# A change to a kernel

A Trainium2 kernel in raw Bass. Each change is traced through the code before it is run; then its result is given, and at the end why.

## The inputs

From the reference program:

~~~python
D_MODEL = 1024
BATCH = 1
SEQ = 512
DEPTH = 1
GLA_HEADS = 4
GLA_DK = D_MODEL // 2 // GLA_HEADS
GLA_DV = D_MODEL // GLA_HEADS
GLA_QK_W = GLA_HEADS * GLA_DK
GLA_V_W = GLA_HEADS * GLA_DV
GLA_GATE_RANK = 16
GLA_GATE_NORMALIZER = 16.0
GLA_LOG_GATE_MIN = -0.5
GLA_CHUNK = 64
SWA_HEADS = 8
SWA_KV_HEADS = 2
SWA_HEAD_DIM = 128
SWA_Q_W = SWA_HEADS * SWA_HEAD_DIM
SWA_KV_W = SWA_KV_HEADS * SWA_HEAD_DIM
SWA_WINDOW = 128
SWA_BLOCK = 128
ROPE_THETA = 10000.0
D_FF = -(-8 * D_MODEL // (3 * 256)) * 256
NORM_EPS = 1e-6
IN_SPLITS = (GLA_QK_W, GLA_QK_W, GLA_V_W, GLA_V_W, GLA_GATE_RANK, GLA_GATE_RANK,
             SWA_Q_W, SWA_KV_W, SWA_KV_W, D_MODEL, D_MODEL)
D_IN = sum(IN_SPLITS)
MEM_LEN = 256
DA_HEADS = 8
DA_HEAD_DIM = 64
DA_QK = DA_HEADS * 2 * DA_HEAD_DIM
DA_V = DA_HEADS * 2 * DA_HEAD_DIM
Q_BLOCK = 128
SSD_EXPAND = 2
SSD_INNER = SSD_EXPAND * D_MODEL
SSD_HEAD_DIM = 64
SSD_HEADS = SSD_INNER // SSD_HEAD_DIM
SSD_GROUPS = 4
SSD_STATE = 128
def setup_inputs(seed=0):
    out = dict(first_inputs(seed))
    for name, value in second_inputs(seed + 1).items():
        if name != "x":
            out[name + "_2"] = value
    return out
def setup_inputs(seed=0):
    import zlib
    import numpy as np
    out = dict(_drawn_inputs(seed))
    spreads = {}
    factors = {'gla_gate_bias_fwd': 8.0,
     'gla_gate_bias_bwd': 8.0,
     'gla_out_norm_g': 5.75,
     'swa_q_norm_g': 8.0,
     'swa_k_norm_g': 8.0,
     'swa_sinks': 8.0,
     'norm_ffn_g': 2.925,
     'ffn1_pre_g_2': 4.055,
     'ffn1_post_g_2': 5.74,
     'mix_pre_g_2': 2.84,
     'mix_post_g_2': 4.493,
     'b_gate_2': 8.0,
     'da_lambda_q1_2': 4.701,
     'da_lambda_k1_2': 8.0,
     'da_subln_g_2': 20.886,
     'ssd_conv_b_2': 4.117,
     'ssd_norm_g_2': 15.7,
     'xa_pre_g_2': 5.467,
     'xa_post_g_2': 25.931,
     'mem_norm_g_2': 3.531,
     'ffn2_pre_g_2': 40.06,
     'ffn2_post_g_2': 200.0,
     'ssd_D_2': 8.0}
    for name, (base, spread) in spreads.items():
        noise = np.random.default_rng([zlib.crc32(name.encode()), seed]).standard_normal(out[name].shape)
        drawn = base * np.exp(spread * noise) if base else spread * noise
        out[name] = __import__('jax').numpy.asarray(drawn.astype(out[name].dtype))
    for name, factor in factors.items():
        out[name] = (out[name] * factor).astype(out[name].dtype)
    return out
~~~

## The kernel

This version passes the check below. Parts that the changes do not touch are left out, as marked.

~~~python
from collections import namedtuple
from contextlib import ExitStack
import numpy as np
import concourse.bass as bass
from concourse import mybir
F32 = mybir.dt.float32
F32R = mybir.dt.float32r
ACT = mybir.ActivationFunctionType
ALU = mybir.AluOpType
AX = mybir.AxisListType.X
P = 128
S = 512
# ... lines 13 to 24 left out
SSD_GROUPS, SSD_HEADS, SSD_P, SSD_STATE = 4, 32, 64, 128
# ... lines 26 to 48 left out
def alloc(nc, ctx, c):
# ... lines 50 to 65 left out
    c.hi_done = ctx.enter_context(nc.semaphore("w_hi_done"))
    c.lo_done = ctx.enter_context(nc.semaphore("w_lo_done"))
# ... lines 68 to 90 left out
def stream_loads(c, sp, stream, following, after=None):
# ... lines 92 to 181 left out
    sem = lambda name: held.enter_context(c.nc.semaphore(tag + name))
# ... lines 183 to 196 left out
        sb, ps, sem = local(c, ctx)
# ... lines 198 to 239 left out
        sem, sb = local(c, ctx)[2], local(c, room)[0]
# ... lines 241 to 284 left out
        sb, ps, sem = local(c, ctx)
# ... lines 286 to 308 left out
        sb, ps, sem = local(c, ctx)
# ... lines 310 to 327 left out
def trunk_programs(c, ctx, room, merged, merged_done, streams, following, gains, parts, y, root_x, banks, lam, dead):
# ... lines 329 to 336 left out
    sem, sb = local(c, ctx)[2], local(c, room)[0]
# ... lines 338 to 507 left out
    def vector(dve):
        def pair(i, n, units, gain):
            for t in range(2):
# ... lines 511 to 517 left out
                dve.sem_inc(root.x_done, 1)
                split_lo(c, dve, i, last)
                root.split_lo(dve, 2 * i + t, KC * n, gain)
        def gate_up(i, f):
# ... lines 522 to 525 left out
            dve.sem_inc(c.acc_free[0], 1)
# ... lines 527 to 581 left out
def front_programs(c, ctx, phase, inputs, gate_inputs, y_hi, y_lo):
    sb, ps, sem = local(c, ctx)
# ... lines 584 to 607 left out
    low_done, lr_done, z_done, clamped, softplus, gated, cum_done = (
# ... lines 609 to 612 left out
    kv_done, states, out_done, squared, total, rstd_done, y_done, y_hi_done, y_lo_done, chain, log_done = (
# ... lines 614 to 620 left out
    def y_split_hi(act, i):
        for e in range(2):
            act.wait_ge(y_done, 2 * i + e + 1)
# ... lines 624 to 651 left out
    def tensor(pe):
# ... lines 653 to 679 left out
        def gate_z(i):
# ... lines 681 to 685 left out
            for d in range(2):
                pe.matmul(b[(0 if i == 0 else 2) + d][:], ups[32 * d:32 * d + 16, i * P:(i + 1) * P], lr[32 * d:32 * d + 16, :],
                          start=True, stop=True).then_inc(z_done, 1)
        def score(i):
            pe.wait_ge(ready, 6 * (i + 1))
            if i > 0:
                pe.wait_ge(y_done, 2 * i)
# ... lines 693 to 784 left out
    def scalar(act):
# ... lines 786 to 837 left out
        def output_gate(i, e):
            wait_tile(c, act, 0, 6 * i + 4 + e)
            if e == 0:
                act.wait_ge(y_done, 2 * i)
            act.activation(gate[:, e, :], c.acc[e][:], ACT.Silu).then_inc(c.acc_free[e], 1)
            wait_evacuated(c, act, 0, 6 * i + 4 + e)
            act.sem_inc(gate_done, 1)
# ... lines 845 to 917 left out
    def vector(dve):
# ... lines 919 to 949 left out
        def rooted(to, k, scale=1.0):
            wait_tile(c, dve, 0, k)
            return dve.scalar_tensor_tensor(to, c.acc[k % 2][:], scale, rstd0[:], ALU.mult, ALU.mult).then_inc(c.acc_free[k % 2], 1)
        def clamp(i):
            if i >= 2:
                dve.wait_ge(exps, 4 * (i - 1))
            for d, bias in enumerate(("gla_gate_bias_fwd", "gla_gate_bias_bwd")):
                dve.wait_ge(z_done, 2 * i + d + 1)
# ... lines 958 to 1006 left out
        def normed_output(i):
            dve.wait_ge(rstd_done, i + 1)
            dve.wait_ge(gate_done, 2 * i + 2)
            for e in range(2):
                chained(dve.scalar_tensor_tensor(y[:, e, :], b[e][:], vec(c, "gla_out_norm_g", e), rstd[:],
                                                 ALU.mult, ALU.mult))
                dve.tensor_tensor(y[:, e, :], y[:, e, :], gate[:, e, :], ALU.mult).then_inc(y_done, 1)
# ... lines 1014 to 1016 left out
        for bank in range(2):
            dve.sem_inc(c.acc_free[bank], 1)
# ... lines 1019 to 1065 left out
        dve.sem_inc(gate_raw, 1)
# ... lines 1067 to 1074 left out
        dve.sem_inc(gate_raw, 1)
# ... lines 1076 to 1104 left out
class Attention:
    def __init__(self, c, ctx, keys, maps, dv, scale, bias, turns=2, places=None, banks=None):
        sb, ps, sem = local(c, ctx)
# ... lines 1108 to 1129 left out
    def start_pe(self, pe):
        pe.sem_inc(self.turned, 2 * NT)
        pe.sem_inc(self.outs, self.dv)
    def start_dve(self, dve):
        dve.sem_inc(self.read, 2)
        dve.sem_inc(self.y_free, self.dv)
    def start_act(self, act):
        act.sem_inc(self.pt_done, self.turns)
# ... lines 1138 to 1149 left out
    def maxima(self, dve, g, par, floor=3e38):
        dve.wait_ge(self.turned, (g + 1) * NT)
        for n in range(NT):
            count = self.keys[n][1] * P
            for m in range(self.maps):
                j = n * self.maps + m
                dve.wait_ge(self.scored, g * self.n + j + 1)
                dve.sem_inc(self.seen, 1)
# ... lines 1158 to 1196 left out
class GatedTiles:
    def __init__(self, c, ctx, y, out):
        sb, ps, sem = local(c, ctx)
# ... lines 1200 to 1212 left out
    def argument(self, dve, i, u, g):
# ... lines 1214 to 1218 left out
        dve.sem_inc(self.args, 1)
# ... lines 1220 to 1230 left out
def swa_programs(c, ctx, phase, y_hi, y_lo, tables, y_gla, part, linear):
    sb, ps, sem = local(c, ctx)
# ... lines 1233 to 1254 left out
        for to, src in zip((bias, cos, sin), tables):
# ... lines 1256 to 1310 left out
    def scalar(act):
# ... lines 1312 to 1314 left out
        act.sem_inc(mixed_free, 1)
# ... lines 1316 to 1446 left out
def mix_programs(c, ctx, phase, y, attended, before, out_hi, out_lo):
    sb, ps, sem = local(c, ctx)
    last_head, finish_hi, finish_lo, y_done = attended
# ... lines 1450 to 1454 left out
    def tensor(pe):
        enter(c, phase)
        multiply_tile(c, pe, 0, 0, 0, [(c.h_hi, c.h_lo)], between=last_head(pe, SWA_KV - 1))
        multiply_tile(c, pe, 0, 1, 1, [y], norm=Ready(y_done, 1))
# ... lines 1459 to 1498 left out
GH = SSD_HEADS // SSD_GROUPS
# ... lines 1500 to 1503 left out
        sb, ps, sem = local(c, ctx)
# ... lines 1505 to 1516 left out
        for to, src in zip((self.keep, self.last), self.sources):
# ... lines 1518 to 1563 left out
        to = (self.x, self.e)[n]
# ... lines 1565 to 1602 left out
def branch_programs(c, ctx, stream, following, places, y_hi, y_lo, causal, gain, part, steps, root_x, banks, lam, first_units, x_root):
    phase = (stream, following, c.unit, c.tile)
    c.unit, c.tile = c.unit + stream.n, c.tile + stream.tiles
    sb, ps, sem = local(c, ctx)
# ... lines 1607 to 1617 left out
    v_turned, squared, total, rstd_done, y_done, hi_done, lo_done, chain, scaled, v_done = (
# ... lines 1619 to 1726 left out
    def scalar(act):
        enter(c, phase)
        def take_v_tok(g):
# ... lines 1730 to 1732 left out
            act.sem_inc(v_done, 1)
# ... lines 1734 to 1741 left out
        def y_split(g):
            act.wait_ge(y_done, g + 1)
# ... lines 1744 to 1798 left out
    def vector(dve):
# ... lines 1800 to 1834 left out
        def normed_output(g):
# ... lines 1836 to 1841 left out
            dve.sem_inc(y_done, 1)
# ... lines 1843 to 1853 left out
        for g in range(H):
# ... lines 1855 to 1877 left out
            if g == STEPS_BEHIND:
                for n in range(2):
# ... lines 1880 to 1883 left out
                    dve.sem_inc(steps.halved, 1)
# ... lines 1885 to 1906 left out
        dve.wait_ge(gated, KC)
    return Programs(sync, tensor, scalar, vector, gpsimd)
def middle_block(c, ctx, front, swa, mix, merged, merged_done, streams, s_branch, following, gains, parts, part, places, causal, steps):
    sb, ps, sem = local(c, ctx)
    root_x = sb("root_x", [P, S])
    banks = [ps(f"bank{n}") for n in range(6)]
    lam = LambdaTerms(c, ctx, banks[5])
    sb("before_y", [P, LINE])
    dead, c.dead = c.dead, range(c.dead.stop, lam.products.num)
    with ExitStack() as room:
        trunk, first_units, x_root = trunk_programs(c, ctx, room, merged, merged_done, streams, s_branch, gains, parts, part, root_x, banks, lam, dead)
    y_hi, y_lo = (sb(name, [P, KC, S], F32R) for name in ("y_da_hi", "y_da_lo"))
    branch = branch_programs(c, ctx, s_branch, following, places, y_hi, y_lo, causal, gains[3], part, steps, root_x, banks,
                             lam, first_units, x_root)
    c.dead = range(c.dead.start, sem("end").num)
    end = c.unit, c.tile
    block = ctx.enter_context(c.nc.Block())
    @block.sync
    def _(sp):
        front.sync(sp)
        swa.sync(sp)
        mix.sync(sp)
        trunk.sync(sp)
        branch.sync(sp)
    @block.tensor
    def _(pe):
        front.tensor(pe)
        swa.tensor(pe)
        mix.tensor(pe)
        trunk.tensor(pe)
        branch.tensor(pe)
    @block.scalar
    def _(act):
        front.scalar(act)
        swa.scalar(act)
        mix.scalar(act)
        trunk.scalar(act)
        branch.scalar(act)
    @block.vector
    def _(dve):
        front.vector(dve)
        swa.vector(dve)
        mix.vector(dve)
        trunk.vector(dve)
        branch.vector(dve)
    @block.gpsimd
    def _(pool):
        trunk.gpsimd(pool)
    c.unit, c.tile = end
def scan_units(a):
    order = [(n, g) for g in range(SSD_GROUPS) for n in ("b", "c", *(f"{n}{j}" for j in range(GH // 2) for n in "xz"))]
    index = {"b": 0, "c": 1, **{f"x{j}": 2 + j for j in range(4)}, **{f"z{j}": 6 + j for j in range(4)}}
    units = [(KC, lambda i, n=n, g=g: a["w_ssd"][g, index[n]]) for n, g in order]
    units += [(KC, lambda i, g=g: a["w_ssd_out"][g, 0]) for g in range(KC)]
    return units, {u: k for k, u in enumerate(order + [("gate", g) for g in range(KC)])}
EARLY = 6
HID = 110976
EARLY_AT = 209536
PLACES = {"y_ssd_lo": HID + 2560, "y_ssd_early": EARLY_AT, "heads_hi": HID, "heads_lo": HID + 16384, "keys": HID + 32768, "v_tok": HID + 40960, "v": HID + 49152,
          "q": HID + 53248, "s0": HID + 61440, "s1": HID + 65536, "mem_h_hi": HID + 69632, "mem_h_lo": HID + 77824,
          "pt": HID + 86016}
@programs
def scan_programs(c, ctx, phase, places, tok, scratch, part, y_out, gates, y_split):
    sb, ps, sem = local(c, ctx)
    GP, G = GH // 2, SSD_GROUPS
    u, conv = sb("conv_in", [P, 2, LINE + S]), sb("conv", [P, 2, S])
    xs, zs = sb("xs", [P, 2, S]), sb("z_silu", [P, 2, S])
    b_, c_, b_tok = sb("b", [P, S]), sb("c", [P, S]), sb("b_tok", [P, NT, P])
    cb, decay, m = sb("cb", [P, NT, P]), sb("decay", [P, 2, S]), sb("m", [P, 2, S])
    xdt, xend, state = sb("x_dt", [P, NT, P]), sb("x_to_end", [P, 3, P]), sb("state", [P, 3, P])
    moved, pair_decay, sq, rstd = sb("moved", [P, S]), sb("pair_decay", [P, S]), sb("sq", [P, S]), sb("rstd", [P, S])
    mask = sb("mask", [P, P])
    rows, pair_rows = sb("rows", [P, 2, 2, S]), sb("pair_rows", [P, 2, S])
    y_low, early = y_split
    early_hi, early_lo = sem("early_hi"), sem("early_lo")
    px, pst, pb, pn, pd, po = (ps(n) for n in ("px", "pst", "pb", "pn", "pd", "po"))
    mask_in, padded, rows_in = sem("mask_in"), sem("padded"), [sem("rows0"), sem("rows1")]
    taken, convolved, chain, silued, z_done = sem("taken"), sem("conv"), sem("chain"), sem("silu"), sem("z_silu")
    b_turned, b_tok_done, cb_raw, cb_done = sem("b_turned"), sem("b_tok"), sem("cb_raw"), sem("cb")
    turned, x_dt, x_end, state_raw, states = sem("x_turned"), sem("x_dt"), sem("x_end"), sem("state_raw"), sem("states")
    cut_done, decayed, pair_decayed, weighed = sem("cut"), sem("decay"), sem("pair_decay"), sem("m")
    off_done, diag_done, moved_done, skip_done, joined, y_done = (
        sem("off"), sem("diag"), sem("moved"), sem("skip"), sem("joined"), sem("y"))
    squared, total, log_done, rstd_done, y_out_done = sem("squared"), sem("total"), sem("log"), sem("rstd"), sem("y_out")
    squares, summed = c.ssq, sem("summed")
    at = lambda t: slice(t * P, (t + 1) * P)
    CONV = ["b", "c"] + [f"x{j}" for j in range(GP)]
    small = lambda name, n: c.small[:, SMALL[name][0] + n:SMALL[name][0] + n + 1]
    by_head = lambda ap: ap.rearrange("p t (h d) -> p t h d", h=2)
    rate = lambda i, j, kind, n: tok[:, i, kind, 0:n, 2 * j:2 * j + 2].unsqueeze(3).to_broadcast([P, n, 2, SSD_P])
    def sync(sp):
        enter(c, phase)
        def load_rows(p):
            s, (i, j) = p % 2, divmod(p, GP)
            sp.dma_start(rows[:, s], scratch[i, j].unsqueeze(0).to_broadcast([P, 2, S])).then_inc(rows_in[s], 16)
            for h in range(2):
                sp.dma_start(pair_rows[64 * h:64 * h + 64, s, :],
                             scratch[i, j, h].unsqueeze(0).to_broadcast([64, S])).then_inc(rows_in[s], 16)
        behind = {places[f"x{j + 1}", i] if j + 1 < GP else places["b", i + 1]: GP * i + j
                  for i in range(G) for j in range(GP) if GP * i + j + 2 < GP * G}
        n = c.stream.n
        for k in range(n):
            ahead, unit = (c.stream, k + 2) if k + 2 < n else (c.following, k + 2 - n)
            chunks, src = ahead.units[unit]
            load_unit(c, sp, k % 2, chunks, src(0), 2 * (c.unit + k) + 1, c.stream.units[k][0])
            if k == 1:
                sp.dma_start(mask[:], c.fwd_mask).then_inc(mask_in, 16)
                load_rows(0)
                load_rows(1)
            if k in behind:
                sp.wait_ge(pair_decayed, behind[k] + 1)
                load_rows(behind[k] + 2)
    def tensor(pe):
        enter(c, phase)
        def unit(name, i, between=None):
            k = places[name, i]
            multiply_tile(c, pe, 0, k, k, [(c.h_hi, c.h_lo)], between=between)
        def turn_b(i):
            pe.wait_ge(silued, 6 * i + 1)
            if i > 0:
                pe.wait_ge(cb_done, i)
            for t in range(NT):
                mm = pe.transpose(pb[:, at(t)], b_[:, at(t)], c.ident[:])
            mm.then_inc(b_turned, 1)
        def c_by_b(i):
            pe.wait_ge(silued, 6 * i + 2)
            pe.wait_ge(b_tok_done, i + 1)
            for t in range(NT):
                mm = pe.matmul(pb[:, at(t)], b_[:, at(t)], c_[:, at(t)], start=True, stop=True)
            mm.then_inc(cb_raw, 1)
        def turn_x(p):
            i, j = divmod(p, GP)
            pe.wait_ge(silued, 6 * i + 3 + j)
            if p > 0:
                pe.wait_ge(x_dt, p)
            for t in range(NT):
                mm = pe.transpose(px[:, at(t)], xs[:, j % 2, at(t)], c.ident[:])
            mm.then_inc(turned, 1)
        def make_states(p):
            pe.wait_ge(x_end, p + 1)
            if p > 0:
                pe.wait_ge(states, 5 * p)
            for t in range(3):
                mm = pe.matmul(pst[:, at(t)], b_tok[:, t, :], xend[:, t, :], start=True, stop=True)
            mm.then_inc(state_raw, 1)
        def outputs(p):
            pe.wait_ge(states, 5 * (p + 1))
            if p > 0:
                pe.wait_ge(moved_done, p)
                pe.wait_ge(skip_done, p)
            for t in range(1, NT):
                mm = pe.matmul(po[:, at(t)], state[:, t - 1, :], c_[:, at(t)], start=True, stop=True)
            mm.then_inc(off_done, 1)
            pe.wait_ge(weighed, p + 1)
            for t in range(NT):
                for h in range(2):
                    mm = pe.matmul(pd[64 * h:64 * h + 64, at(t)], xdt[:, t, SSD_P * h:SSD_P * (h + 1)],
                                   m[:, h, at(t)], start=True, stop=True)
            mm.then_inc(diag_done, 1)
        def mean_square(i):
            pe.wait_ge(summed, GP * (i + 1))
            if i > 0:
                pe.wait_ge(rstd_done, i)
            pe.matmul(pn[:], c.ones[:], squares[:], start=True, stop=True).then_inc(total, 1)
        def between(behind):
            def steps(chunk):
# ... lines 2073 to 2075 left out
        for i in range(G):
            p = GP * i
# ... lines 2078 to 2088 left out
            for j in range(2, GP):
                unit(f"x{j}", i, between({0: [(turn_x, p + j - 1)], 6: [(make_states, p + j - 1)]}))
                unit(f"z{j}", i, between({5: [(outputs, p + j - 1)]}))
        p = GP * G
# ... lines 2093 to 2095 left out
        unit("gate", 3, between({5: [(mean_square, G - 1)]}))
        for g in range(4, KC):
            unit("gate", g)
    def scalar(act):
# ... lines 2100 to 2109 left out
        def silu(name, i):
# ... lines 2111 to 2114 left out
            if n == 1 and i > 0:
                act.wait_ge(off_done, GP * i)
            if n >= 2 and GP * i + n - 2 >= 2:
                act.wait_ge(skip_done, GP * i + n - 3)
            to = (b_[:], c_[:])[n] if n < 2 else xs[:, n % 2, :]
            act.activation(to, conv[:, n % 2, :], ACT.Silu).then_inc(silued, 1)
        def z_silu(j, i):
            k, p = places[f"z{j}", i], GP * i + j
            wait_tile(c, act, 0, k)
            if p >= 2:
                act.wait_ge(y_done, p - 1)
            act.activation(zs[:, j % 2, :], c.acc[k % 2][:], ACT.Silu).then_inc(c.acc_free[k % 2], 1)
            wait_evacuated(c, act, 0, k)
            act.sem_inc(z_done, 1)
            split_hi(c, act, 0, k)
        def decays(p):
            i, j = divmod(p, GP)
# ... lines 2132 to 2139 left out
            if p > 0:
                act.wait_ge(moved_done, p)
            act.activation(pair_decay[:], pair_rows[:, p % 2, :], ACT.Exp).then_inc(pair_decayed, 1)
        def square(p):
            i, j = divmod(p, GP)
            act.wait_ge(y_done, p + 1)
            act.wait_ge(summed, p)
            if j == 0:
                if i > 0:
                    act.wait_ge(total, i)
                act.activation(squares[:], y_out[:, p, :], ACT.Square).then_inc(summed, 1)
            else:
                act.activation(sq[:], y_out[:, p, :], ACT.Square).then_inc(squared, 1)
        def root(i):
            act.wait_ge(total, i + 1)
            if i > 0:
                act.wait_ge(y_out_done, GP * i)
# ... lines 2157 to 2169 left out
        for i in range(G):
# ... lines 2171 to 2177 left out
            for j in range(GP):
# ... lines 2179 to 2182 left out
                if j == 0 and i > 0:
                    square(GP * i - 1)
                z_silu(j, i)
                act.preload_act_table_set(EXP_LN_SET)
                decays(GP * i + j)
                if j > 0:
                    square(GP * i + j - 1)
# ... lines 2190 to 2194 left out
        square(GP * G - 1)
        gate(2)
        act.preload_act_table_set(EXP_LN_SET)
        root(G - 1)
        act.preload_act_table(ACT.Sigmoid)
        for g in range(3, KC):
            gate(g)
            if g < KC - 1:
                for p in (2 * g - 6, 2 * g - 5):
                    if p < EARLY:
                        act.activation(early[:, p, :], y_out[:, p, :], ACT.Copy).then_inc(early_hi, 1)
    def vector(dve):
        enter(c, phase)
        n_ = [0]
        def convolve(name, i):
            n = CONV.index(name)
            dve.wait_ge(taken, 6 * i + n + 1)
            wait_evacuated(c, dve, 0, places[name, i])
            for k in (2, 1, 0):
                ins = dve.scalar_tensor_tensor(conv[:, n % 2, :], u[:, n % 2, k:k + S], small("ssd_conv_w_2", 24 * i + 6 * k + n),
                                               conv[:, n % 2, :], ALU.mult, ALU.add)
                if k:
                    n_[0] += 1
                    ins.then_inc(chain, 1)
                    dve.wait_ge(chain, n_[0])
                else:
                    ins.then_inc(convolved, 1)
        def low(name, i):
            split_lo(c, dve, 0, places[name, i])
        def mask_cb(i):
            dve.wait_ge(cb_raw, i + 1)
            dve.tensor_tensor(cb[:], pb[:].rearrange("p (t l) -> p t l", t=NT),
                              mask[:].unsqueeze(1).to_broadcast([P, NT, P]), ALU.mult).then_inc(cb_done, 1)
        def cut(p):
            i, j = divmod(p, GP)
            dve.wait_ge(rows_in[p % 2], 48 * (p // 2 + 1))
            for h in range(2):
                by_chunk = rows[:, p % 2, h].rearrange("p (t l) -> p t l", t=NT)
                ins = dve.tensor_tensor(by_chunk, by_chunk, tok[:, i, SUM, :, 2 * j + h:2 * j + h + 1].to_broadcast([P, NT, P]), ALU.min)
            ins.then_inc(cut_done, 1)
        def weigh(p):
            dve.wait_ge(decayed, p + 1)
            if p % GP == 0:
                dve.wait_ge(cb_done, p // GP + 1)
            if p > 0:
                dve.wait_ge(diag_done, p)
            dve.tensor_tensor(m[:], decay[:], cb[:].rearrange("p t l -> p (t l)").unsqueeze(1).to_broadcast([P, 2, S]),
                              ALU.mult).then_inc(weighed, 1)
        def scale_x(p):
            i, j = divmod(p, GP)
            dve.wait_ge(turned, p + 1)
            if p > 0:
                dve.wait_ge(diag_done, p)
            dve.tensor_tensor(by_head(xdt[:]), by_head(px[:].rearrange("p (t l) -> p t l", t=NT)), rate(i, j, DT, NT),
                              ALU.mult).then_inc(x_dt, 1)
            dve.wait_ge(x_dt, p + 1)
            if p > 0:
                dve.wait_ge(state_raw, p)
            dve.tensor_tensor(by_head(xend[:]), by_head(xdt[:, 0:3]), rate(i, j, TO_END, 3), ALU.mult).then_inc(x_end, 1)
        def make_states(p):
            i, j = divmod(p, GP)
            dve.wait_ge(state_raw, p + 1)
            if p > 0:
                dve.wait_ge(off_done, p)
            dve.tensor_copy(state[:, 0, :], pst[:, at(0)]).then_inc(states, 1)
            for t in (1, 2):
                dve.wait_ge(states, 5 * p + (1 if t == 1 else 3))
                for h in range(2):
                    cols, r = slice(SSD_P * h, SSD_P * (h + 1)), 2 * j + h
                    dve.scalar_tensor_tensor(state[:, t, cols], state[:, t - 1, cols], tok[:, i, WHOLE, t, r:r + 1],
                                             pst[:, t * P + SSD_P * h:t * P + SSD_P * (h + 1)],
                                             ALU.mult, ALU.add).then_inc(states, 1)
        def finish(p):
            i, j = divmod(p, GP)
            dve.wait_ge(off_done, p + 1)
            dve.wait_ge(pair_decayed, p + 1)
            if p > 0:
                dve.wait_ge(joined, p)
            dve.tensor_tensor(moved[:, P:], po[:, P:], pair_decay[:, P:], ALU.mult).then_inc(moved_done, 1)
            dve.wait_ge(diag_done, p + 1)
# ... lines 2275 to 2280 stand in the diff
                dve.wait_ge(squared, (GP - 1) * i + j)
                dve.wait_ge(summed, p)
                dve.tensor_tensor(squares[:], squares[:], sq[:], ALU.add).then_inc(summed, 1)
        def normed_output(i):
            dve.wait_ge(rstd_done, i + 1)
            for p in range(GP * i, GP * (i + 1)):
                dve.scalar_tensor_tensor(y_out[:, p, :], y_out[:, p, :], small("ssd_norm_g_2", p), rstd[:],
                                         ALU.mult, ALU.mult).then_inc(y_out_done, 1)
        dve.memset(u[:, :, 0:3], 0.0).then_inc(padded, 1)
        dve.wait_ge(c.used, c.unit)
        dve.tensor_tensor(part[:, KC - 1, :], part[:, KC - 1, :], c.acc[1][:], ALU.mult).then_inc(c.acc_free[1], 1)
        for h, cols in unit_halves(KC):
            dve.wait_ge(c.hi_done, 2 * (c.unit + 1) + 1 + h)
            dve.tensor_tensor(c.w_lo[:, 1, cols], c.raw[:, 1, cols], c.w_hi[:, 1, cols].bitcast(F32),
                              ALU.subtract).then_inc(c.lo_done, 1)
        dve.wait_ge(padded, 1)
        dve.wait_ge(mask_in, 16)
        for i in range(G):
            p = GP * i
            convolve("b", i)
# ... lines 2301 to 2306 stand in the diff
                convolve(f"x{j}", i)
                low(f"x{j}", i)
                cut(p + j)
# ... lines 2310 to 2315 stand in the diff
                make_states(p + j)
                weigh(p + j)
                if p + j > 0:
                    gather(p + j - 1)
                if j == 2 and i > 0:
# ... lines 2321 to 2326 stand in the diff
        low("gate", 3)
        normed_output(G - 1)
        for g in range(4, KC):
            low("gate", g)
            for p in (2 * g - 8, 2 * g - 7):
                if p < EARLY:
                    dve.wait_ge(early_hi, p + 1)
                    dve.tensor_tensor(y_low[:, p, :], y_out[:, p, :], early[:, p, :].bitcast(F32),
                                      ALU.subtract).then_inc(early_lo, 1)
# ... lines 2336 to 2348 stand in the diff
    y_low, early = split
    early_lo, y_out_done = scanned
    low = [y_low[:, n * KC:(n + 1) * KC, :] for n in range(2)]
    high = [c.h_hi, c.h_lo]
    memory = MemoryNorm(c, ctx, *memory)
    sb, ps, sem = local(c, ctx)
    hi_done, lo_done, sum_done = sem("y_hi"), sem("y_lo"), sem("sum")
    class Halves:
        def ready(self, pe, k):
            if k < EARLY:
                pe.wait_ge(early_lo, k + 1)
            else:
                pe.wait_ge(lo_done, k - EARLY + 1)
    class FirstHigh:
        def __getitem__(self, at):
            rows, j, cols = at
            return (early if j < EARLY else c.h_hi)[rows, j, cols]
    def sync(sp):
        enter(c, phase)
        n = c.stream.n
        for k in range(n):
            ahead, unit = (c.stream, k + 2) if k + 2 < n else (c.following, k + 2 - n)
            chunks, src = ahead.units[unit]
            load_unit(c, sp, k % 2, chunks, src(0), 2 * (c.unit + k) + 1, c.stream.units[k][0])
            if k == 1:
                memory.on_sync(sp)
    def tensor(pe):
        enter(c, phase)
        for g in range(KC):
            multiply_tile(c, pe, 0, 2 * g, g, list(zip([FirstHigh(), c.h_lo], low)), norm=Halves() if g == 0 else None)
            if g == 3:
                memory.on_tensor(pe)
    def scalar(act):
        enter(c, phase)
        act.wait_ge(c.used, c.unit)
        act.wait_ge(y_out_done, 2 * KC)
        for k in range(EARLY, 2 * KC):
            act.activation(high[k // KC][:, k % KC, :], y[:, k, :], ACT.Copy).then_inc(hi_done, 1)
        for k in range(2 * KC):
            split_hi(c, act, 0, k)
            if k in (2, 3):
                memory.square(act, k - 2)
            if k == 7:
                act.preload_act_table_set(EXP_LN_SET)
                memory.roots(act)
            if k in (9, 11):
                memory.take_hi(act, (k - 9) // 2)
    def vector(dve):
        enter(c, phase)
        for k in range(EARLY, 2 * KC):
            dve.wait_ge(hi_done, k - EARLY + 1)
            dve.tensor_tensor(low[k // KC][:, k % KC, :], y[:, k, :], high[k // KC][:, k % KC, :].bitcast(F32),
                              ALU.subtract).then_inc(lo_done, 1)
        for g in range(KC):
            split_lo(c, dve, 0, 2 * g)
            if g == 2:
                memory.add(dve)
            if g in (4, 5):
                memory.normalize(dve, g - 4)
            if g in (5, 6):
                memory.take_lo(dve, g - 5)
            wait_tile(c, dve, 0, 2 * g + 1)
            dve.tensor_tensor(gates[:, g, :], gates[:, g, :], c.acc[g % 2][:], ALU.mult).then_inc(c.acc_free[g % 2], 1)
            wait_evacuated(c, dve, 0, g)
            dve.tensor_tensor(part[:, g, :], part[:, g, :], gates[:, g, :], ALU.add).then_inc(sum_done, 1)
            split_lo(c, dve, 0, 2 * g + 1)
    return Programs(sync, tensor, scalar, vector, None), (sum_done, memory.lo_done)
def cross_units(a):
    heads = range(1, XA_HEADS)
    order = ([("k", 0, e) for e in range(2)] + [("mo", t) for t in range(KC)] + [("v", 0, e) for e in range(2)]
             + [(n, g, e) for g in heads for n in "kv" for e in range(2)]
             + [("q", g, e) for g in range(XA_HEADS) for e in range(2)]
             + [("xo", t) for t in range(4)] + [("xo", t, n) for n in range(2) for t in range(4, KC)])
    def source(name, n, *rest):
        if name in ("mo", "xo"):
            return a["w_mix_out_2" if name == "mo" else "w_xo"][n]
        return a["w_xa"][n // 2, 6 * (n % 2) + 2 * "kvq".index(name) + rest[0]]
    return [(KC, lambda i, u=u: source(*u)) for u in order], {u: k for k, u in enumerate(order)}
def last_down_units(a, name, parts, whole):
    order = list(range(whole)) + 2 * list(range(whole, KC))
    return [(e - b, lambda i, t=t, b=b, e=e: a[name][t, :, b * P:e * P]) for t in order for b, e in parts]
def tail_programs(c, held, streams, places, parts, at, mem_h, y, gains, out, valued):
# ... lines 2431 to 2439 left out
    with ExitStack() as own:
        ctx = Scope(held, own)
        sb, ps, sem = local(c, ctx)
# ... lines 2443 to 2792 left out
        def vector(dve):
# ... lines 2794 to 2909 left out
            with dve.Fori(1, FFC) as i:
# ... lines 2911 to 2913 left out
                dve.sem_inc(c.acc_free[0], 1)
# ... lines 2915 to 3091 left out
    for to, gu, dn in (("", "w_ffn_in", "w_ffn_out"), ("1_2", "ffn1_w_gu_2", "ffn1_w_down_2"), ("2_2", "ffn2_w_gu_2", "ffn2_w_down_2")):
# ... lines 3093 to 3152 left out
~~~

## The check

Each version is built for the chip and then run in the instruction-level simulator with its race detector on. The run must end, and the outputs must be finite and agree with the reference within bounds. A version can fail by a data race, a semaphore race, a deadlock, NaN or inf, wrong values, a read of memory that it has not written, or a refusal by the build. The simulator fills memory that was never written with NaN and refuses most reads of bytes that still belong to an earlier tile.

## Change 1, to the kernel above

~~~diff
--- before.py
+++ after.py
@@ -2275,6 +2275,13 @@
             dve.wait_ge(silued, 6 * i + 3 + j)
             dve.scalar_tensor_tensor(y_out[:, p, :], xs[:, j % 2, :], small("ssd_D_2", p), pd[:],
                                      ALU.mult, ALU.add).then_inc(skip_done, 1)
+            dve.wait_ge(moved_done, p + 1)
+            dve.wait_ge(skip_done, p + 1)
+            dve.tensor_tensor(y_out[:, p, P:], y_out[:, p, P:], moved[:, P:], ALU.add).then_inc(joined, 1)
+        def by_silu(p):
+            dve.wait_ge(joined, p + 1)
+            dve.wait_ge(z_done, p + 1)
+            dve.tensor_tensor(y_out[:, p, :], y_out[:, p, :], zs[:, p % 2, :], ALU.mult).then_inc(y_done, 1)
         def gather(p):
             i, j = divmod(p, GP)
             if j > 0:
@@ -2301,6 +2308,7 @@
             low("b", i)
             if i > 0:
                 finish(p - 1)
+                by_silu(p - 1)
             convolve("c", i)
             low("c", i)
             for j in range(GP):
@@ -2310,6 +2318,8 @@
                 if j > 0:
                     finish(p + j - 1)
                 low(f"z{j}", i)
+                if j > 0:
+                    by_silu(p + j - 1)
                 if j == 0:
                     mask_cb(i)
                 scale_x(p + j)
@@ -2321,6 +2331,7 @@
                     normed_output(i - 1)
         low("gate", 0)
         finish(GP * G - 1)
+        by_silu(GP * G - 1)
         low("gate", 1)
         low("gate", 2)
         gather(GP * G - 1)
@@ -2336,13 +2347,6 @@
     def gpsimd(pool):
         enter(c, phase)
         pool.sem_clear(c.dead)
-        for p in range(GP * G):
-            pool.wait_ge(moved_done, p + 1)
-            pool.wait_ge(skip_done, p + 1)
-            pool.tensor_tensor(y_out[:, p, P:], y_out[:, p, P:], moved[:, P:], ALU.add).then_inc(joined, 1)
-            pool.wait_ge(joined, p + 1)
-            pool.wait_ge(z_done, p + 1)
-            pool.tensor_tensor(y_out[:, p, :], y_out[:, p, :], zs[:, p % 2, :], ALU.mult).then_inc(y_done, 1)
     return Programs(sync, tensor, scalar, vector, gpsimd), (early_lo, y_out_done)
 @programs
 def values_programs(c, ctx, phase, y, split, scanned, gates, part, memory):
~~~

### Trace

1. The diff, hunk by hunk.
 - Hunk 1: `finish(p)` gains waits on `moved_done` and `skip_done`, then an add of `moved[:, P:]` into `y_out[:, p, P:]` incrementing `joined`. A new `by_silu(p)` waits `joined` and `z_done`, multiplies `y_out[:, p, :]` by `zs[:, p % 2, :]` and increments `y_done`.
 - Hunk 2: `by_silu(p - 1)` follows `finish(p - 1)` after `low("b", i)` when i > 0.
 - Hunk 3: `by_silu(p + j - 1)` follows `low(f"z{j}", i)` when j > 0.
 - Hunk 4: `by_silu(GP * G - 1)` follows the last `finish`.
 - Hunk 5: the Pool loop over 16 pairs goes, with its four waits per trip. `pool.sem_clear(c.dead)` stays.

2. Hunk 1, data order. For p = 0, `moved[:, P:]` is written by `.then_inc(moved_done, 1)` and `y_out[:, 0, :]` by `.then_inc(skip_done, 1)`, both on the Vector queue. Does the add read them too early? The Trainium skill's VectorE page says the per-op drain does not make a same-engine read-after-write safe, so a wait is needed. The added `dve.wait_ge(moved_done, p + 1)` and `dve.wait_ge(skip_done, p + 1)` are 1 and 1 for p = 0, and 16 and 16 for p = 15. Each semaphore gets one increment per pair, so a value p + 1 names exactly this pair's write. Closed by those two waits.

3. `by_silu` reads the joined `y_out`. `dve.wait_ge(joined, p + 1)` covers the second-to-fourth chunk; the first chunk was written by the skip instruction, already waited on through `skip_done`. `zs[:, p % 2, :]` comes from ScalarE. The increment is `act.sem_inc(z_done, 1)`, separate from the activation, so could it fire early? `wait_evacuated(c, act, 0, k)` stands in front of it and the activation increments `c.acc_free`; its body is left out. The removed Pool code read `zs` behind the same `z_done` value, so the consumer's guard is carried over intact, whatever engine holds it.

4. Overwrites. `moved` is written again by `finish(p + 1)` after `dve.wait_ge(joined, p)` with its own p, that is `joined` at 1 for pair 1. The add now sits earlier in program order on the same queue, so that wait is satisfiable and still orders the read against the write. `zs` slot 0 is rewritten for p = 2 after `act.wait_ge(y_done, p - 1)`, that is 1, the completion of `by_silu(0)`. For p = 15 it is 14, the completion of `by_silu(13)`, same slot 1. Both are exact.

5. Later readers of `y_out`. `square(p)` waits `act.wait_ge(y_done, p + 1)`. `normed_output(i)` rewrites `y_out` on Vector after `rstd_done` i + 1; `root(i)` waits `total`, the PE's `mean_square` waits `summed` at 4(i + 1), and the fourth increment follows squares that waited `y_done`. The chain reaches back to `by_silu` of all four pairs.

6. Does Vector now wait for something that needs a later Vector instruction? Take i = 0, j = 1: `finish(0)`, `low("z1", 0)`, `by_silu(0)` waiting `z_done` 1. That comes from `z_silu(0, 0)`, which needs tile z0. The unit order is b, c, x0, z0, x1, z1, and tile z0 needs weights prepared by calls before iteration j = 1. `z_silu(0, 0)` waits `y_done` only for p >= 2. It precedes `decays(0)` on ScalarE, and Vector has already passed `weigh(0)`, which waits `decayed` 1. Hence `z_done` 1 has been issued before Vector reaches this point.

7. Middle trip, i = 1, j = 0, p = 4: `finish(3)` then `by_silu(3)` waiting `z_done` 4, from `z_silu(3, 0)`. That waited `y_done` 2, given by `by_silu(1)` at j = 2 of i = 0. ScalarE issued it before `decays(3)`, whose `decayed` 4 was consumed by `weigh(3)`. ScalarE's `square(3)` stands before `z_silu(0, 1)` and waits `y_done` 4, which `by_silu(3)` gives without needing anything of `z_silu(0, 1)`. No circle.

8. Same trip, j = 2: `by_silu(5)` waits `z_done` 6, from `z_silu(1, 1)`, which waited `y_done` 4, met at step 7. Then `z_silu(2, 1)` for p = 6 waits `y_done` 5, given by `by_silu(4)` in iteration j = 1. This matters because `low("z2", 1)` may depend on the `split_hi` inside `z_silu(2, 1)` and stands before `by_silu(5)`; the needed `by_silu(4)` lies earlier still. `gather(5)` waits `squared` from `square(5)`, which waits `y_done` 6; `by_silu(5)` precedes `gather(5)` in the same iteration.

9. Last trip: `low("gate", 0)`, `finish(15)`, `by_silu(15)` waiting `z_done` 16 from `z_silu(3, 3)`, before `decays(15)` and so before the passed `weigh(15)`. `square(15)` waits `y_done` 16 and `gather(15)` comes after. In each `finish`, the PE-side waits are unchanged, and the new ones wait only on Vector's own earlier instructions.

10. Semaphores. `joined` and `y_done` each had one incrementer, Pool, and now have one, Vector, 16 increments each in a queue the PSUM page calls strict FIFO. Each `joined` increment is waited on before the matching `y_done`. Pool's clear of `c.dead` never named this phase's live semaphores in the passing code, and the other engines already used them without waiting for Pool. The following `values_programs` has `None` for Pool, so nothing printed follows it.

11. Operands: all F32 in SBUF, starting at partition 0, equal shapes [128, 384] or [128, 512]. The Vector page's hang condition needs two inputs in different quadrants, absent here. In-place output has identical addressing. No space is allocated, and no PSUM bank gains an access.

12. Weighing: the riskiest new access is `by_silu` reading `zs` and the joined `y_out`, closed by `dve.wait_ge(joined, p + 1)` and `dve.wait_ge(z_done, p + 1)`. The riskiest wait is `z_done` on the Vector queue, shown satisfiable at first, middle and last trips by the order on ScalarE. No fault is found; the forecast is a pass, with small doubt for the hidden helper bodies.

Verdict before the run: it passes the check (chance of passing: 93 in 100).

### Result

The version failed with a semaphore race.

~~~text
SemaphoreRace: PE (I-14283) increments semaphore 251:20_turned from 0 to 8 but is not ordered after Pool (I-20377), which cleared it: on hardware the increment may land before that and be discarded.
~~~

## Trying a fix

PE's I-14283 raises semaphore 251, `20_turned`, from 0 to 8. With NT = 4 that is `pe.sem_inc(self.turned, 2 * NT)` in `start_pe`, likely of a later attention in the same block. Pool's I-20377 cleared that number, likely through `pool.sem_clear(c.dead)` in the scan. Before the change, Pool cleared, then incremented `joined` and `y_done`; Vector and ScalarE waited for these, and PE's waits on their results led back to the clear. Hunk 5 deleted the Pool loop, so Pool signals nobody in the scan. The repair has to supply one signal after the clear that PE's chain passes through. `joined` serves, since its two printed waits can each count one more: p Vector increments plus Pool's before `finish(p)`, p + 1 plus Pool's in `by_silu(p)`. It takes no new semaphore.

~~~diff
--- before.py
+++ after.py
@@ -2270,5 +2270,5 @@
             dve.wait_ge(pair_decayed, p + 1)
             if p > 0:
-                dve.wait_ge(joined, p)
+                dve.wait_ge(joined, p + 1)
             dve.tensor_tensor(moved[:, P:], po[:, P:], pair_decay[:, P:], ALU.mult).then_inc(moved_done, 1)
             dve.wait_ge(diag_done, p + 1)
@@ -2280,5 +2280,5 @@
             dve.tensor_tensor(y_out[:, p, P:], y_out[:, p, P:], moved[:, P:], ALU.add).then_inc(joined, 1)
         def by_silu(p):
-            dve.wait_ge(joined, p + 1)
+            dve.wait_ge(joined, p + 2)
             dve.wait_ge(z_done, p + 1)
             dve.tensor_tensor(y_out[:, p, :], y_out[:, p, :], zs[:, p % 2, :], ALU.mult).then_inc(y_done, 1)
@@ -2348,4 +2348,5 @@
         enter(c, phase)
         pool.sem_clear(c.dead)
+        pool.sem_inc(joined, 1)
     return Programs(sync, tensor, scalar, vector, gpsimd), (early_lo, y_out_done)
 @programs
~~~

`by_silu(0)` needs `joined` 2, which takes Pool's increment, so `y_done` and everything behind it follow the clear, PE's later `turned` increment included. Each wait counts every increment issued so far, so Pool's cannot stand in for one of Vector's. Pool needs nothing from the scan to give its increment, so no circle arises. Left over are a hidden use of `joined` and a later Pool clear that leaned on the removed waits. A pass is likely. Chance of passing: 84 in 100.

The patched version passed the check.

The pass confirms that a Pool signal after the clear, carried on by Vector, removes the reported race; the patched version was not run on a chip. That the increment comes from a later attention in the same block rests on left-out lines. The patch cures the fault and leaves both operations on Vector. It gives up only Vector's independence of Pool before the first `by_silu`. The removed loop already made Vector wait for Pool a little later, from `finish(1)` on, through `dve.wait_ge(joined, p)`. The shifted counts were tested only together.

## Why change 1 failed

The rule is the message's: an increment that is meant to count after the clear of its semaphore must be ordered after that clear. That engines synchronise only through semaphores is the Trainium skill's, in its architecture overview.

In the passing kernel the order ran through printed lines: `square` waited on `y_done` and raised `summed`, and PE's `mean_square` waited on `summed`. With Pool's signal counted in `joined`, the same path leads back to the clear.

By the message a chip could discard the increment; `maxima`, which waits on `self.turned`, could then likely hang. How often the clear would really come late is not run.

The trace in hindsight. Step 10 went wrong. It wrote that the clear "never named this phase's live semaphores" and that "nothing printed follows it" on Pool. Both remarks look at this phase and at Pool alone. Whether another engine uses a cleared number in a later phase was never asked.

The printed code gave enough to ask it. The deleted lines held every Pool increment of this phase behind `pool.sem_clear(c.dead)`. `c.dead = range(c.dead.start, sem("end").num)` shows a range of numbers from earlier allocations, and `start_pe` shows PE incrementing a semaphore directly, with no wait before it in that method.

Step 1 counted the removed waits but not what the removed increments ordered. Step 12 inherits the gap: it looks for the risk only in the moved arithmetic and its waits. The value and deadlock checks in steps 2 to 9 concern the moved arithmetic, which is not what failed; the patched version keeps it and passes.

To carry over. When a change removes or moves increments or waits that follow a clear of semaphores for reuse, check that every later increment of a cleared number, on whatever engine and in whatever phase, is still ordered after the clear.
